# Pool layer's output stage over four PSUM banks, filler matmuls in the router, and rebalanced cache copies

A Trainium2 kernel in raw Bass, reviewed for correctness before it was run.

## The reference

~~~python
import math
import jax, jax.numpy as jnp
from jax import lax
import numpy as np
D_MODEL = 1024
BATCH = 1
SEQ = 256
DEPTH = 2
DEC_BATCH = 8
DEC_SEQ = 1
PAST_LEN = 2048
PAGE_SIZE = 128
N_HEADS = 16
HEAD_DIM = 64
WINDOWS = (128, 512, 2048)
DILATIONS = (1, 4, 16)
N_DGROUPS = 3
BAND = 128
N_BUCKETS = 32
MAX_DISTANCE = 2048
POOL_WINDOWS = (2, 4, 8, 16)
POOL_CH = D_MODEL // 4
POOL_STATE = max(POOL_WINDOWS) - 1
N_EGROUPS = 4
EXPERTS_PER_GROUP = 4
N_EXPERTS = N_EGROUPS * EXPERTS_PER_GROUP
TOP_K = 2
D_EXPERT = D_MODEL // 2
MOE_BLOCK = 1024
N_ATT = (DEPTH + 1) // 2
N_POOL = DEPTH // 2
RMS_EPS = 1e-6
NEG = -1e30
kernel_name = 'hybrid_dilated_pool_hmoe_step'
def rms_norm(x, g):
    xf = x.astype(jnp.float32)
    y = xf * lax.rsqrt(jnp.mean(xf * xf, axis=-1, keepdims=True) + RMS_EPS) * g.astype(jnp.float32)
    return y.astype(x.dtype)
def t5_bucket(dist):
    max_exact = N_BUCKETS // 2
    df = jnp.maximum(dist, max_exact).astype(jnp.float32)
    large = max_exact + (jnp.log(df / max_exact) / math.log(MAX_DISTANCE / max_exact)
                         * (N_BUCKETS - max_exact)).astype(jnp.int32)
    large = jnp.minimum(large, N_BUCKETS - 1)
    return jnp.where(dist < max_exact, dist, large)
def project_qkv(u, w_qkv, q_gain, k_gain):
    b, t, _ = u.shape
    z = jnp.einsum('btd,df->btf', u, w_qkv).reshape(b, t, N_DGROUPS, 3, N_HEADS, HEAD_DIM)
    q = rms_norm(z[:, :, :, 0], q_gain[:, None, :])
    k = rms_norm(z[:, :, :, 1], k_gain[:, None, :])
    return q, k, z[:, :, :, 2]
def softmax_parts(s, valid):
    s = jnp.where(valid, s, NEG)
    m = jnp.max(s, axis=-1, keepdims=True)
    p = jnp.exp(s - m)
    den = jnp.sum(p, axis=-1)
    return p, den, m[..., 0] + jnp.log(den)
def dilated_band(q, k, v, window, dilation, bias_tab):
    b, s_len, h, e = q.shape
    n_step = window // dilation
    n_sub = -(-s_len // dilation)
    nb = -(-n_sub // BAND)
    lp = nb * BAND
    pad = lp * dilation - s_len
    def to_sub(t):
        t = jnp.pad(t, ((0, 0), (0, pad), (0, 0), (0, 0)))
        return t.reshape(b, lp, dilation, h, e).transpose(0, 2, 1, 3, 4).reshape(b, dilation, nb, BAND, h, e)
    def with_prev(t):
        prev = jnp.pad(t[:, :, :-1], ((0, 0), (0, 0), (1, 0), (0, 0), (0, 0), (0, 0)))
        return jnp.concatenate([prev, t], axis=3)
    def from_sub(t):
        t = t.reshape((b, dilation, lp) + t.shape[4:])
        t = jnp.swapaxes(t, 1, 2)
        return t.reshape((b, lp * dilation) + t.shape[3:])[:, :s_len]
    qs = to_sub(q)
    ks = with_prev(to_sub(k))
    vs = with_prev(to_sub(v))
    qi = jnp.arange(BAND)[:, None]
    kj = jnp.arange(2 * BAND)[None, :]
    step = BAND + qi - kj
    blk = jnp.arange(nb)[:, None, None]
    valid = (step >= 0) & (step <= n_step) & ((blk > 0) | (kj >= BAND))
    bias = bias_tab.astype(jnp.float32)[t5_bucket(jnp.maximum(step, 0) * dilation)]
    sc = jnp.einsum('brnqhe,brnkhe->brnhqk', qs, ks, preferred_element_type=jnp.float32) * (HEAD_DIM ** -0.5)
    sc = sc + jnp.transpose(bias, (2, 0, 1))
    p, den, lse = softmax_parts(sc, valid[:, None])
    o = jnp.einsum('brnhqk,brnkhe->brnqhe', p, vs.astype(jnp.float32)) / jnp.moveaxis(den, 3, 4)[..., None]
    return from_sub(o), from_sub(jnp.moveaxis(lse, 3, 4))
def dilated_gather(q, k_ext, v_ext, buf_len, window, dilation, bias_tab):
    t_new = q.shape[1]
    n_step = window // dilation
    steps = jnp.arange(n_step + 1)
    idx = buf_len + jnp.arange(t_new)[:, None] - steps[None, :] * dilation
    valid = idx >= 0
    idx = jnp.maximum(idx, 0)
    kg = k_ext[:, idx]
    vg = v_ext[:, idx]
    bias = bias_tab.astype(jnp.float32)[t5_bucket(steps * dilation)].T
    sc = jnp.einsum('bthe,btmhe->bhtm', q, kg, preferred_element_type=jnp.float32) * (HEAD_DIM ** -0.5)
    sc = sc + bias[:, None, :]
    p, den, lse = softmax_parts(sc, valid)
    o = jnp.einsum('bhtm,btmhe->bthe', p, vg.astype(jnp.float32)) / jnp.swapaxes(den, 1, 2)[..., None]
    return o, jnp.swapaxes(lse, 1, 2)
def merge_groups(outs, lses):
    w = jax.nn.softmax(jnp.stack(lses), axis=0)
    return jnp.sum(w[..., None] * jnp.stack(outs), axis=0)
def attn_prompt(u, w_qkv, q_gain, k_gain, w_o, rel_bias):
    b, t, _ = u.shape
    q, k, v = project_qkv(u, w_qkv, q_gain, k_gain)
    outs, lses, new_kv = [], [], []
    for g, (win, dil) in enumerate(zip(WINDOWS, DILATIONS)):
        tab = rel_bias[:, g * N_HEADS:(g + 1) * N_HEADS]
        o, l = dilated_band(q[:, :, g], k[:, :, g], v[:, :, g], win, dil, tab)
        outs.append(o)
        lses.append(l)
        keep = min(win, t)
        new_kv.append(jnp.stack([k[:, t - keep:, g], v[:, t - keep:, g]], axis=2))
    o = merge_groups(outs, lses).reshape(b, t, N_HEADS * HEAD_DIM).astype(u.dtype)
    return jnp.einsum('btf,fd->btd', o, w_o), new_kv
def attn_sample(u, bufs, w_qkv, q_gain, k_gain, w_o, rel_bias):
    b, t, _ = u.shape
    q, k, v = project_qkv(u, w_qkv, q_gain, k_gain)
    outs, lses, new_kv = [], [], []
    for g, (win, dil) in enumerate(zip(WINDOWS, DILATIONS)):
        buf = bufs[g]
        buf_len = buf.shape[1]
        k_ext = jnp.concatenate([buf[:, :, 0], k[:, :, g].astype(buf.dtype)], axis=1)
        v_ext = jnp.concatenate([buf[:, :, 1], v[:, :, g].astype(buf.dtype)], axis=1)
        tab = rel_bias[:, g * N_HEADS:(g + 1) * N_HEADS]
        o, l = dilated_gather(q[:, :, g], k_ext, v_ext, buf_len, win, dil, tab)
        outs.append(o)
        lses.append(l)
        new_kv.append(jnp.stack([k_ext[:, -buf_len:], v_ext[:, -buf_len:]], axis=2))
    o = merge_groups(outs, lses).reshape(b, t, N_HEADS * HEAD_DIM).astype(u.dtype)
    return jnp.einsum('btf,fd->btd', o, w_o), new_kv
def pool_mix(u_ext, n_out, w, bias, scale):
    bsz, length, _ = u_ext.shape
    uf = u_ext.astype(jnp.float32)
    cs = jnp.concatenate([jnp.zeros_like(uf[:, :1]), jnp.cumsum(uf, axis=1)], axis=1)
    e = jnp.arange(length - n_out, length)
    parts = []
    for gi, win in enumerate(POOL_WINDOWS):
        sl = slice(gi * POOL_CH, (gi + 1) * POOL_CH)
        cg = cs[:, :, sl]
        total = cg[:, e + 1] - cg[:, jnp.maximum(e + 1 - win, 0)]
        cnt = jnp.minimum(win, e + 1).astype(jnp.float32)
        parts.append(total / cnt[None, :, None] - uf[:, length - n_out:, sl])
    z = jnp.stack(parts, axis=2)
    y = jnp.einsum('bngc,gcf->bngf', z, w.astype(jnp.float32)).reshape(bsz, n_out, D_MODEL)
    y = (y + bias.astype(jnp.float32)) * scale.astype(jnp.float32)
    return y.astype(u_ext.dtype)
def route(u, wgr, bgr, wer, ber):
    uf = u.astype(jnp.float32)
    pg = jax.nn.softmax(uf @ wgr.astype(jnp.float32) + bgr.astype(jnp.float32), axis=-1)
    gi = jnp.argmax(pg, axis=-1)
    gw = jnp.max(pg, axis=-1)
    le = (uf @ wer.astype(jnp.float32) + ber.astype(jnp.float32)).reshape(-1, N_EGROUPS, EXPERTS_PER_GROUP)
    le_sel = jnp.take_along_axis(le, gi[:, None, None], axis=1)[:, 0]
    tv, ti = lax.top_k(le_sel, TOP_K)
    pw = jax.nn.softmax(tv, axis=-1) * gw[:, None]
    eid = gi[:, None] * EXPERTS_PER_GROUP + ti
    return jnp.sum(jax.nn.one_hot(eid, N_EXPERTS, dtype=jnp.float32) * pw[..., None], axis=1)
def moe_ffn(h, g_norm, wgr, bgr, wer, ber, wg, wu, wd):
    b, t, d = h.shape
    n = b * t
    u = rms_norm(h, g_norm).reshape(n, d)
    gates = route(u, wgr, bgr, wer, ber).astype(u.dtype)
    def experts(args):
        ub, gb = args
        a = jnp.einsum('td,edf->tef', ub, wg)
        c = jnp.einsum('td,edf->tef', ub, wu)
        hh = jax.nn.silu(a) * c * gb[:, :, None]
        return jnp.einsum('tef,efd->td', hh, wd)
    if n > MOE_BLOCK and n % MOE_BLOCK == 0:
        out = lax.map(experts, (u.reshape(-1, MOE_BLOCK, d), gates.reshape(-1, MOE_BLOCK, N_EXPERTS))).reshape(n, d)
    else:
        out = experts((u, gates))
    return h + out.reshape(b, t, d).astype(h.dtype)
def setup_inputs(seed: int = 0) -> dict:
    key = jax.random.key(seed)
    ks = jax.random.split(key, 24)
    def nrm(k, shape, s=1.0):
        return s * jax.random.normal(k, shape, jnp.float32)
    def gain(k, shape):
        return 1.0 + 0.02 * jax.random.normal(k, shape, jnp.float32)
    qkv_cols = N_DGROUPS * 3 * N_HEADS * HEAD_DIM
    hd = N_HEADS * HEAD_DIM
    return {
        'x_prompt': nrm(ks[0], (BATCH, SEQ, D_MODEL)),
        'x_sample': nrm(ks[1], (DEC_BATCH, DEC_SEQ, D_MODEL)),
        'cache_kv_w128': nrm(ks[2], (N_ATT, DEC_BATCH, min(WINDOWS[0], PAST_LEN), 2, N_HEADS, HEAD_DIM)),
        'cache_kv_w512': nrm(ks[3], (N_ATT, DEC_BATCH, min(WINDOWS[1], PAST_LEN), 2, N_HEADS, HEAD_DIM)),
        'cache_kv_w2048': nrm(ks[4], (N_ATT, DEC_BATCH, min(WINDOWS[2], PAST_LEN), 2, N_HEADS, HEAD_DIM)),
        'state_pool': nrm(ks[5], (N_POOL, DEC_BATCH, POOL_STATE, D_MODEL)),
        'w_qkv': nrm(ks[6], (N_ATT, D_MODEL, qkv_cols), D_MODEL ** -0.5),
        'q_norm': gain(ks[7], (N_ATT, N_DGROUPS, HEAD_DIM)),
        'k_norm': gain(ks[8], (N_ATT, N_DGROUPS, HEAD_DIM)),
        'w_o': nrm(ks[9], (N_ATT, hd, D_MODEL), hd ** -0.5),
        'rel_bias': nrm(ks[10], (N_BUCKETS, N_DGROUPS * N_HEADS), 0.1),
        'attn_norm': gain(ks[11], (N_ATT, D_MODEL)),
        'pool_norm': gain(ks[12], (N_POOL, D_MODEL)),
        'pool_w': nrm(ks[13], (N_POOL, len(POOL_WINDOWS), POOL_CH, POOL_CH), POOL_CH ** -0.5),
        'pool_b': nrm(ks[14], (N_POOL, D_MODEL), 0.01),
        'pool_scale': gain(ks[15], (N_POOL, D_MODEL)),
        'ffn_norm': gain(ks[16], (DEPTH, D_MODEL)),
        'router_group_w': nrm(ks[17], (DEPTH, D_MODEL, N_EGROUPS), D_MODEL ** -0.5),
        'router_group_b': nrm(ks[18], (DEPTH, N_EGROUPS), 0.01),
        'router_expert_w': nrm(ks[19], (DEPTH, D_MODEL, N_EXPERTS), D_MODEL ** -0.5),
        'router_expert_b': nrm(ks[20], (DEPTH, N_EXPERTS), 0.01),
        'w_gate': nrm(ks[21], (DEPTH, N_EXPERTS, D_MODEL, D_EXPERT), D_MODEL ** -0.5),
        'w_up': nrm(ks[22], (DEPTH, N_EXPERTS, D_MODEL, D_EXPERT), D_MODEL ** -0.5),
        'w_down': nrm(ks[23], (DEPTH, N_EXPERTS, D_EXPERT, D_MODEL), D_EXPERT ** -0.5),
    }
def reference(x_prompt, x_sample, cache_kv_w128, cache_kv_w512, cache_kv_w2048, state_pool,
              w_qkv, q_norm, k_norm, w_o, rel_bias, attn_norm, pool_norm, pool_w, pool_b,
              pool_scale, ffn_norm, router_group_w, router_group_b, router_expert_w,
              router_expert_b, w_gate, w_up, w_down):
    hp, hs = x_prompt, x_sample
    kv_p = [[], [], []]
    kv_s = [[], [], []]
    pool_p, pool_s = [], []
    for i in range(DEPTH):
        if i % 2 == 0:
            a = i // 2
            up = rms_norm(hp, attn_norm[a])
            us = rms_norm(hs, attn_norm[a])
            yp, newp = attn_prompt(up, w_qkv[a], q_norm[a], k_norm[a], w_o[a], rel_bias)
            ys, news = attn_sample(us, (cache_kv_w128[a], cache_kv_w512[a], cache_kv_w2048[a]),
                                   w_qkv[a], q_norm[a], k_norm[a], w_o[a], rel_bias)
            for g in range(N_DGROUPS):
                kv_p[g].append(newp[g])
                kv_s[g].append(news[g])
        else:
            p = i // 2
            up = rms_norm(hp, pool_norm[p])
            us = rms_norm(hs, pool_norm[p])
            yp = pool_mix(up, up.shape[1], pool_w[p], pool_b[p], pool_scale[p])
            pool_p.append(up[:, -POOL_STATE:])
            u_ext = jnp.concatenate([state_pool[p].astype(us.dtype), us], axis=1)
            ys = pool_mix(u_ext, us.shape[1], pool_w[p], pool_b[p], pool_scale[p])
            pool_s.append(u_ext[:, -POOL_STATE:])
        hp = hp + yp
        hs = hs + ys
        hp = moe_ffn(hp, ffn_norm[i], router_group_w[i], router_group_b[i], router_expert_w[i],
                     router_expert_b[i], w_gate[i], w_up[i], w_down[i])
        hs = moe_ffn(hs, ffn_norm[i], router_group_w[i], router_group_b[i], router_expert_w[i],
                     router_expert_b[i], w_gate[i], w_up[i], w_down[i])
    new_kv_w128_prompt = jnp.stack(kv_p[0])
    new_kv_w512_prompt = jnp.stack(kv_p[1])
    new_kv_w2048_prompt = jnp.stack(kv_p[2])
    new_pool_prompt = jnp.stack(pool_p)
    new_kv_w128_sample = jnp.stack(kv_s[0])
    new_kv_w512_sample = jnp.stack(kv_s[1])
    new_kv_w2048_sample = jnp.stack(kv_s[2])
    new_pool_sample = jnp.stack(pool_s)
    return (hp, hs, new_kv_w128_prompt, new_kv_w512_prompt, new_kv_w2048_prompt, new_pool_prompt,
            new_kv_w128_sample, new_kv_w512_sample, new_kv_w2048_sample, new_pool_sample)
_drawn_inputs = setup_inputs
def setup_inputs(seed=0):
    import zlib
    import numpy as np
    out = dict(_drawn_inputs(seed))
    spreads = {}
    factors = {'q_norm': 3.537,
     'k_norm': 3.595,
     'attn_norm': 2.818,
     'pool_b': 4.857,
     'pool_scale': 11.793,
     'router_expert_b': 19.989,
     'pool_norm': 2.909,
     'ffn_norm': 5.045,
     'router_group_b': 8.0}
    for name, (base, spread) in spreads.items():
        noise = np.random.default_rng([zlib.crc32(name.encode()), seed]).standard_normal(out[name].shape)
        drawn = base * np.exp(spread * noise) if base else spread * noise
        out[name] = __import__('jax').numpy.asarray(drawn.astype(out[name].dtype))
    for name, factor in factors.items():
        out[name] = (out[name] * factor).astype(out[name].dtype)
    return out
~~~

## The kernel before

This version passed the check below.

Parts that the change does not touch are left out, as marked.

~~~python
from contextlib import ExitStack
import concourse.bass as bass
from concourse import mybir
ALU = mybir.AluOpType
ACT = mybir.ActivationFunctionType
F32 = mybir.dt.float32
I32 = mybir.dt.int32
AX_X = mybir.AxisListType.X
ds = bass.ds
P = 128
DILATIONS = (1, 4, 16)
WINDOWS = (128, 512, 2048)
POOL_WINDOWS = (2, 4, 8, 16)
NEG = -1e30
RMS_EPS = 1e-6
class Chain:
    def __init__(self, eng, sem):
        self.eng, self.sem, self.base, self.k, self.i, self.per = eng, sem, 0, 0, 0, 0
    def __call__(self, instruction):
        instruction.then_inc(self.sem, 1)
        self.k += 1
        self.eng.wait_ge(self.sem, self.i * self.per + (self.base + self.k))
    def enter(self, i, per, first=0):
        self.base += self.k - first * per
        self.k, self.i, self.per = 0, i, per
    def leave(self, end):
        assert self.k == self.per, (self.k, self.per)
        self.base += end * self.per
        self.k, self.i, self.per = 0, 0, 0
def build(nc, x_prompt, x_sample, cache_w128, cache_w512, cache_w2048, state_pool, w_qkv, q_norm,
# ... lines 31 to 34 left out
    _, SEQ, D = x_prompt.shape
    NS = x_sample.shape[0]
    T = SEQ + NS
    KT = D // P
    G = len(WINDOWS)
    NB, GH = rel_bias.shape
    H = GH // G
    HD = D // H
    PAIRS = H // 2
    BH = NS * H
    NE = w_gate.shape[1]
    FT = w_gate.shape[3] // P
    NG = router_group_w.shape[2]
    EPG = NE // NG
    NR = NG + NE
    LAYERS = w_gate.shape[0]
    STATE = state_pool.shape[2]
    BV = 3 * P
    CW = 512
    SLOT = KT * CW
    TPC = CW // P
    NZ = 3 * KT
    NQK = 2 * KT
    CHUNKS = G * NZ // TPC
    caches = (cache_w128, cache_w512, cache_w2048)
    kv_p, kv_s = (kv128_p, kv512_p, kv2048_p), (kv128_s, kv512_s, kv2048_s)
    HALF = NS // 2
    CAP = 64
    NP = NE // 2
    MAX_ROUNDS = LAYERS * NP * -(-T // CAP)
    assert SEQ == 2 * P and BH == P and KT * P == D and LAYERS == 2 and NZ // TPC == 6
    v_dram = nc.dram_tensor("v_of_samples", [G, NS, D], F32, kind="Internal").ap()
    bias_dram = nc.dram_tensor("bias_by_distance", [H, G, BV], F32, kind="Internal").ap()
    with ExitStack() as ctx:
        def sb(name, shape):
            return ctx.enter_context(nc.sbuf_tensor(name, shape, F32))
        def sem(name):
            return ctx.enter_context(nc.semaphore(name))
# ... lines 73 to 82 left out
        NVEC = 6 * KT + 2 * G
# ... lines 84 to 98 left out
        rounds_i = ctx.enter_context(nc.sbuf_tensor("rounds_i", [1, LAYERS * (NP + 1)], I32))
# ... lines 100 to 164 left out
        PAD = POOL_WINDOWS[-1]
        A0 = 2 * SLOT
        pw = cut(A0, (KT, D // 4), region_a)
        inv_count = cut(A0 + 2048, (4, SEQ), region_a)
        state = cut(A0 + 3072, (D,), region_a)
        state_sum = cut(A0 + 4096, (4, NS), region_a)
        ext = cut(A0 + 4128, (2, 2, PAD + SEQ), region_a)
        pool_z = cut(A0 + 5216, (KT, T), region_a)
        pool_tok = cut(A0 + 7328, (D,), region_a)
        ybuf = cut(A0 + 8352, (2, T), region_a)
        zs_tmp = cut(A0 + 8880, (2, NS), region_a)
        wide_ext = cut(A0 + 8896, (2, 2, PAD + SEQ), region_a)
        bank = [ctx.enter_context(nc.psum_tensor(f"bank{n}", [P, 512], F32)) for n in range(8)]
        spread_bank = [bank[n] for n in (2, 3, 6, 7)]
        z_bank = [bank[n] for n in (0, 1, 6, 7)]
        x_landed, ident_landed, vecs_landed = sem("x_landed"), sem("ident_landed"), sem("vecs_landed")
        tri_landed = sem("tri_landed")
        bias_parts_landed, consts_landed = sem("bias_parts_landed"), sem("consts_landed")
        cache_copied = sem("cache_copied")
        ring_full = [sem(f"ring_full{n}") for n in range(6)]
        dve_own, pool_own = sem("dve_own"), sem("pool_own")
        setup_done, vecs_turned, bias_made = sem("setup_done"), sem("vecs_turned"), sem("bias_made")
        bias_copied, bias_stored = sem("bias_copied"), sem("bias_stored")
        x_turned, h_filled = sem("x_turned"), sem("h_filled")
        squares_ready, sums_ready = sem("squares_ready"), sem("sums_ready")
        root_ready, u_ready = sem("root_ready"), sem("u_ready")
        z_ready, zsq_ready, zsum_ready = sem("z_ready"), sem("zsq_ready"), sem("zsum_ready")
        zroot_ready, zn_ready, zn_kept = sem("zroot_ready"), sem("zn_ready"), sem("zn_kept")
# ... lines 193 to 220 left out
        pool_landed, state_summed, pooled = sem("pool_landed"), sem("state_summed"), sem("pooled")
        wide_pooled = sem("wide_pooled")
        pool_y_ready, pool_y_added = sem("pool_y_ready"), sem("pool_y_added")
        pool_turned, pool_tok_ready, pool_sent = sem("pool_turned"), sem("pool_tok_ready"), sem("pool_sent")
        y_turned, y_ready, y_sent = sem("y_turned"), sem("y_ready"), sem("y_sent")
        block = ctx.enter_context(nc.Block())
        BIAS_BANK = (3, 4, 5)
        TILES = G * NZ
        def qk_count(tile):
            return tile // NZ * NQK + tile % NZ
        def tiles_until(count):
            return (count - 1) // NQK * NZ + (count - 1) % NQK + 1
        COPIES = {"first_chunks": 7, "chunk": (3, 3, 3), "last_chunks": 3, "sample_half": (2, 0), "head": (1, 2), "heads_end": 3,
                  "router_0": 7, "pair": (((1, 0, 0), (1, 0, 1)), ((1, 0, 1), (1, 0, 1))), "pool": 14}
        ATTN_G, POOL_G, FFN_G, POOL_B, POOL_S = 0, KT, (2 * KT, 3 * KT), 4 * KT, 5 * KT
        QK_G = 6 * KT
        N_CONSTS = 5 + 2 * LAYERS
        N_ROUTER = 2 * LAYERS
        SENT_PER_G = 4
        RING_KV = CHUNKS // 3
        RING_WO = RING_KV + 2
        qkv_chunks = w_qkv[0].rearrange("(k p) (c n) -> c p k n", p=P, n=CW)
        k_strided = [c[0].rearrange("b (s d) w h e -> b w s d (h e)", d=d)[:, 0, :, 0, :] for c, d in zip(caches, DILATIONS)]
        v_strided = [c[0].rearrange("(b x) (s d) w h e -> x w s b d (h e)", x=2, d=d)[:, 1, :, :, 0, :]
                     for c, d in zip(caches, DILATIONS)]
        expert_w = (w_gate.rearrange("l e (p k) f -> (l e) p k f", p=P),
                    w_up.rearrange("l e (p k) f -> (l e) p k f", p=P),
                    w_down.rearrange("l e (p k) f -> (l e) p k f", p=P))
        SLOTS = ((2, 3, 4), (5, 0, 1))
        FIRST_USES = (RING_WO + 1, RING_WO + 1, RING_WO, 0, 0, 0)
        def by_weight_row(v, n):
            return v.rearrange("t (p k) -> t k p", k=n)
        def norm_sums(pe, n):
            for k in range(KT):
                pe.wait_ge(squares_ready, n * KT + k + 1)
                last = nc.tensor.matmul(bank[7][:, 0:T], ones[:], sq[:, k, :], start=(k == 0), stop=(k == KT - 1))
            last.then_inc(sums_ready, 1)
        def norm_root(act_e, n, h_done, first, per_k=1):
            for k in range(KT):
                act_e.wait_ge(h_done, first + k * per_k)
                nc.scalar.activation(sq[:, k, :], hT[:, k, :], ACT.Square).then_inc(squares_ready, 1)
            act_e.wait_ge(sums_ready, n + 1)
            nc.scalar.activation(rstd[:, 0, :], bank[7][:, 0:T], ACT.Sqrt, bias=epsc[:, 0:1], scale=1.0 / D).then_inc(root_ready, 1)
        def norm_apply(dve, chain, n, gain):
            dve.wait_ge(root_ready, n + 1)
            chain(nc.vector.reciprocal(rstd[:, 1, :], rstd[:, 0, :]))
            for k in range(KT):
                nc.vector.scalar_tensor_tensor(out=uT[:, k, :], in0=hT[:, k, :], scalar=vecs[:, gain + k:gain + k + 1],
                                               in1=rstd[:, 1, :], op0=ALU.mult, op1=ALU.mult).then_inc(u_ready, 1)
        def all_rounds(eng, layer, one_round, pair_start=None, chain=None):
# ... lines 271 to 286 left out
        PIECES = (1, 4, 16)
# ... lines 288 to 293 left out
        ACT_PIECES = (7, 14)
# ... lines 295 to 297 left out
        def _(sp):
            sp.dma_start(x_tok[:, 0:2, :], x_prompt[0].rearrange("(b p) c -> p b c", p=P)).then_inc(x_landed, 16)
            sp.dma_start(x_tok[0:NS, 2, :], x_sample[:, 0, :]).then_inc(x_landed, 16)
            moves_begun = []
            def move_next(count):
                for g, b, n in pieces[len(moves_begun):len(moves_begun) + count]:
                    move(sp, g, b, n)
# ... lines 305 to 318 left out
            for half in range(2):
                for g in range(G):
# ... lines 321 to 325 left out
                    if half == 0 and g < 2:
                        move_next(COPIES["last_chunks"])
                if not half:
                    sp.wait_ge(scored, G * NS)
                    for b in range(4):
                        bias_load(b, b)
                move_next(COPIES["sample_half"][half])
            for s in range(2):
                sp.wait_ge(pv_s_ready, G + s + 1)
# ... lines 335 to 340 left out
            expert(0, 0, 0)
            move_next(3)
            for h in range(4, H):
                sp.wait_ge(biased, h - 3)
                bias_load(h, h % 4)
                move_next(COPIES["head"][h % 2])
            move_next(COPIES["heads_end"])
            sp.wait_ge(biased, H)
            expert(0, 0, 1)
            sp.wait_ge(qk_staged, PAIRS)
            sp.wait_ge(v_staged, PAIRS)
            expert(0, 0, 2)
            expert(1, 1, 0)
            move_next(4)
            sp.wait_ge(wo_ready, KT)
            expert(1, 1, 1)
            expert(1, 1, 2)
            move_next(COPIES["router_0"])
            def next_pair(pair, rounds, copies):
                for what, used, per in ((0, gates_done, 1), (1, ups_done, 1), (2, y_half, 2)):
                    sp.wait_ge(used, rounds * per)
                    for odd in range(2):
                        expert(pair * 2 + odd, odd, what)
                    move_next(copies[what])
            def rounds_at(layer, p):
                at = layer * (NP + 1) + p
                return sp.value_load(rounds_i[0:1, at:at + 1], min_val=1, max_val=MAX_ROUNDS)
            sp.wait_ge(rounds_ready, 1)
            for p in range(1, NP + 1):
                next_pair(p, rounds_at(0, p), COPIES["pair"][0][p % 2])
            move_next(COPIES["pool"])
            sp.wait_ge(rounds_ready, 2)
            for p in range(1, NP):
                next_pair(p + NP, rounds_at(1, p), COPIES["pair"][1][p % 2])
            move_next(len(pieces) - sum(ACT_PIECES) - len(moves_begun))
            for b in range(3):
                sp.wait_ge(y_ready, 2 * (b + 1))
# ... lines 378 to 384 left out
        def _(pool):
# ... lines 386 to 388 left out
            for g in range(G):
# ... lines 390 to 433 left out
                pool.dma_start(kv_s[g][0, :, kv_s[g].shape[2] - 1].rearrange("b w h e -> b w (h e)"),
                               qkv_s[0:NS, 1:3, :]).then_inc(tokens_sent, 16)
            def stage_qk(pair, u):
                one = ds(pair, 1)
                for blk in range(2):
                    nc.gpsimd.tensor_copy(q_st[:, u, :, blk * P:(blk + 1) * P][:, :, ::-1],
                                          qk[:, :, 0, one, blk * P:(blk + 1) * P].rearrange("p g a t -> p (g a) t"))
                nc.gpsimd.tensor_copy(k_st[:, u], qk[:, :, 1, one, 0:SEQ].rearrange("p g a t -> p (g a) t")).then_inc(qk_staged, 1)
            def stage_v(pair, u):
                nc.gpsimd.tensor_copy(v_st[:, u].rearrange("p b (g c) -> p b g c", g=G),
                                      v_tok[:, :, :, ds(pair * P, P)]).then_inc(v_staged, 1)
            pool.wait_ge(tokens_sent, 16 * SENT_PER_G * G + 16)
            for pair in range(2):
# ... lines 447 to 464 left out
            def make_pick(i):
# ... lines 466 to 479 left out
                carry(58)
                nc.gpsimd.tensor_scalar(pair_at[:, 0], pair_at[:, 0], -float(CAP), None, ALU.add).then_inc(shifted, 1)
                pool.wait_ge(shifted, i + 1)
                carry(59)
            def pool_widest():
# ... lines 485 to 495 left out
                chain(nc.gpsimd.tensor_tensor(wide_ext[:, 1 - at, :, PAD:], wide_ext[:, at, :, PAD:],
                                              inv_count[:, gi:gi + 1, :].to_broadcast([P, 2, SEQ]), ALU.mult))
                nc.gpsimd.tensor_tensor(pool_z[:, 2 * gi:2 * gi + 2, 0:SEQ], wide_ext[:, 1 - at, :, PAD:], u2, ALU.subtract).then_inc(wide_pooled, 1)
            pool.wait_ge(consts_landed, 16 * N_CONSTS)
            carry(55).then_inc(place_made, 1)
# ... lines 501 to 506 left out
        def _(ac):
            dma = ac.dma_start
            dma(ident[:], c_ident).then_inc(ident_landed, 16)
            for at, v in ((ATTN_G, attn_norm[0]), (POOL_G, pool_norm[0]), (POOL_B, pool_b[0]), (POOL_S, pool_scale[0])):
                dma(vec_rows[at:at + KT, :], v.rearrange("(k p) -> k p", p=P)).then_inc(vecs_landed, 16)
# ... lines 512 to 570 left out
            def step(i, s, live, behind):
# ... lines 572 to 579 left out
                if s % 2 == 0 and behind >= 4:
                    pair, u = i * 2 + (s // 2 - 2), s // 2 % 2
                    ac.wait_ge(pv_ready, h - 2)
                    for blk in range(2):
                        last = nc.scalar.activation(oT[:, ds(pair, 1), blk * P:(blk + 1) * P],
                                                    bank[6 + u][:, blk * P:(blk + 1) * P][:, ::-1].rearrange("p (a t) -> p a t", a=1), ACT.Copy)
                    last.then_inc(o_copied, 1)
# ... lines 587 to 591 left out
            for s in range(4):
                step(0, s, True, s)
            with ac.Fori(1, H // 4) as i:
                for s in range(4):
                    step(i, s, True, 4)
            step(H // 4, 0, False, H)
            step(H // 4, 2, False, H + 2)
            ac.wait_ge(qk_staged, PAIRS)
            ac.wait_ge(v_staged, PAIRS)
            dma(pw, pool_w[0].rearrange("g (k p) f -> p (g k) f", p=P)).then_inc(pool_landed, 16)
            for gi in range(4):
                dma(inv_count[:, gi, :], c_inv_count[gi:gi + 1, :].to_broadcast([P, SEQ])).then_inc(pool_landed, 16)
            dma(state[0:NS * STATE], state_pool[0].rearrange("b s c -> (b s) c")).then_inc(pool_landed, 16)
            dma(state_sum[0:NS * STATE], c_state_sum).then_inc(pool_landed, 16)
            for layer in range(LAYERS):
                if layer:
                    norm_root(ac, 2, layer_added, 1, per_k=0)
                    for piece in pieces[len(pieces) - ACT_PIECES[1]:]:
                        move(ac, *piece)
                    ac.wait_ge(pool_tok_ready, 1)
                    dma(pool_p[0, 0], pool_tok[0:STATE]).then_inc(pool_sent, 16)
                    dma(pool_s[0, :, STATE - 1, :], pool_tok[STATE:STATE + NS]).then_inc(pool_sent, 16)
                    norm_root(ac, 3, pool_y_added, 1)
                else:
                    norm_root(ac, 1, wo_added, 1)
                    for piece in pieces[len(pieces) - sum(ACT_PIECES):len(pieces) - ACT_PIECES[1]]:
                        move(ac, *piece)
                for b in range(3):
                    n = P if b < 2 else NS
                    for a in range(2):
                        ac.wait_ge(u_turned, 6 * layer + 2 * b + a + 1)
                        nc.scalar.activation(u_tok[0:n, b, a * 512:(a + 1) * 512], bank[2 * b + a][0:n, :], ACT.Copy).then_inc(u_tok_kept, 1)
                for which in range(2):
                    ac.wait_ge(router_arg, 2 * layer + which + 1)
                    v = rt[:, 1, :, 0:NG] if which == 0 else rt[:, 12, :, 0:1]
# ... lines 627 to 650 left out
        def _(dve):
# ... lines 652 to 661 left out
            for k in range(KT):
                dve.wait_ge(x_turned, k + 1)
                vec.tensor_copy(hT[:, k, :], bank[k % 4][:, 0:T]).then_inc(h_filled, 1)
            dve.wait_ge(vecs_turned, 1)
            chain(vec.tensor_copy(vecs[:], bank[6][:, 0:NVEC]))
# ... lines 667 to 677 left out
            for i in range(TILES):
# ... lines 679 to 695 left out
                if b >= 0:
# ... lines 697 to 700 left out
                    vec.tensor_reduce(out=s_keys[:, g, b * H:(b + 1) * H], in_=k_tile.rearrange("p (h e) -> p h e", e=HD),
                                      axis=AX_X, op=ALU.add).then_inc(scored, 1)
            dve.wait_ge(z_turned, TILES)
            dve.wait_ge(zn_kept, G * NQK)
# ... lines 705 to 774 left out
            for m in range(KT):
                dve.wait_ge(wo_ready, m + 1)
                vec.tensor_tensor(hT[:, m, :], bank[m % 2][:, 0:T], hT[:, m, :], ALU.add).then_inc(wo_added, 1)
            def wide(v, n):
                return v.to_broadcast([P, 3, n])
            def router(layer):
# ... lines 781 to 783 left out
                dve.wait_ge(logits_made, 2 * layer + 1)
                vec.tensor_scalar(logits_T[0:NR], bank[6][0:NR, 0:T], brow[:, layer:layer + 1], None, ALU.add).then_inc(logits_biased, 1)
                dve.wait_ge(logits_made, 2 * layer + 2)
                vec.tensor_copy(logits[:, 0:2, :], bank[7][:, 0:2 * NR].rearrange("p (t n) -> p t n", t=2))
# ... lines 788 to 818 left out
                chain(vec.tensor_tensor(r[15][:, :, 0:1], r[14][:, :, 0:1], r[12][:, :, 0:1], ALU.mult))
                vec.tensor_tensor(chosen, r[7], r[10], ALU.add).then_inc(chosen_ready, 1)
                chain(vec.tensor_tensor(r[7], r[7], wide(r[14][:, :, 0:1], NE), ALU.mult))
                chain(vec.tensor_tensor(r[10], r[10], wide(r[15][:, :, 0:1], NE), ALU.mult))
# ... lines 823 to 828 left out
                for b in range(3):
                    last = vec.tensor_tensor(first_pick[:, b, :].rearrange("p (e n) -> p e n", e=2),
                                             slot_no[:].rearrange("p (a n) -> p a n", a=1).to_broadcast([P, 2, CAP]),
                                             position[:, b, 0:2].rearrange("p (e a) -> p e a", a=1).to_broadcast([P, 2, CAP]), ALU.is_equal)
                last.then_inc(first_pick_ready, 1)
                chain(vec.tensor_reduce(out=pair_max, in_=bank[6][:, 128:128 + NE].rearrange("p (n a) -> p n a", a=2), axis=AX_X, op=ALU.max))
                chain(vec.tensor_scalar(pair_rounds, pair_max, float(CAP), 1.0, ALU.is_gt, ALU.add))
                for full in range(2 * CAP, T, CAP):
                    chain(vec.scalar_tensor_tensor(out=pair_rounds, in0=pair_max, scalar=float(full), in1=pair_rounds, op0=ALU.is_gt, op1=ALU.add))
                rf = rounds_f[:, layer, :]
                chain(vec.tensor_copy(rf[:, 0:1], rounds_f[:, 0, NP:]) if layer else vec.memset(rf[:, 0:1], 0.0))
                for p in range(NP):
                    chain(vec.tensor_tensor(rf[:, p + 1:p + 2], rf[:, p:p + 1], pair_rounds[:, p:p + 1], ALU.add))
                vec.tensor_copy(rounds_i[0:1, layer * (NP + 1):(layer + 1) * (NP + 1)], rounds_f[0:1, layer, :]).then_inc(rounds_ready, 1)
            def keep_rows(i):
# ... lines 844 to 848 left out
            def one_round(q, p, layer):
# ... lines 850 to 856 left out
                for m in range(KT):
                    dve.wait_ge(spread, q * KT + (m + 1))
                    vec.tensor_tensor(hT[:, m, :], spread_bank[m % 4][:, 0:T], hT[:, m, :], ALU.add).then_inc(spread_added, 1)
            def experts(layer):
                i = rounds_before(dve, layer) + layer
                keep_rows(i)
                keep_slots(i)
                all_rounds(dve, layer, lambda q, p: one_round(q, p, layer))
                vec.memset(small[:, 62:63], 0.0).then_inc(layer_added, 1)
            norm_apply(dve, chain, 1, FFN_G[0])
            router(0)
            experts(0)
            norm_apply(dve, chain, 2, POOL_G)
            dve.wait_ge(u_ready, 3 * KT)
            dve.wait_ge(pool_landed, 16 * 7)
            chain(vec.memset(ext[:, :, :, 0:PAD], 0.0))
            for gi, win in enumerate(POOL_WINDOWS):
                if gi < len(POOL_WINDOWS) - 1:
                    u2 = uT[:, 2 * gi:2 * gi + 2, 0:SEQ]
                    vec.tensor_copy(ext[:, 0, :, PAD:PAD + 1], u2[:, :, 0:1])
                    chain(vec.tensor_tensor(ext[:, 0, :, PAD + 1:], u2[:, :, 1:], u2[:, :, 0:SEQ - 1], ALU.add))
                    at, sh = 0, 2
                    while sh < win:
                        chain(vec.tensor_tensor(ext[:, 1 - at, :, PAD:], ext[:, at, :, PAD:], ext[:, at, :, PAD - sh:PAD + SEQ - sh], ALU.add))
                        at, sh = 1 - at, sh * 2
                    few = win - 1
                    chain(vec.tensor_tensor(ext[:, 1 - at, :, PAD:PAD + few], ext[:, at, :, PAD:PAD + few],
                                            inv_count[:, gi:gi + 1, 0:few].to_broadcast([P, 2, few]), ALU.mult))
                    vec.tensor_tensor(pool_z[:, 2 * gi:2 * gi + 2, 0:few], ext[:, 1 - at, :, PAD:PAD + few], u2[:, :, 0:few], ALU.subtract)
                    chain(vec.scalar_tensor_tensor(out=pool_z[:, 2 * gi:2 * gi + 2, few:SEQ], in0=ext[:, at, :, PAD + few:], scalar=1.0 / win,
                                                   in1=u2[:, :, few:], op0=ALU.mult, op1=ALU.subtract))
                if gi == 0:
                    dve.wait_ge(state_summed, 1)
                us = uT[:, 2 * gi:2 * gi + 2, SEQ:]
                chain(vec.tensor_tensor(zs_tmp, bank[0][:, 2 * gi * NS:(2 * gi + 2) * NS].rearrange("p (k b) -> p k b", k=2), us, ALU.add))
                vec.scalar_tensor_tensor(out=pool_z[:, 2 * gi:2 * gi + 2, SEQ:], in0=zs_tmp, scalar=1.0 / win, in1=us,
                                         op0=ALU.mult, op1=ALU.subtract).then_inc(pooled, 1)
                dve.wait_ge(pooled, gi + 1)
            for a in range(2):
                dve.wait_ge(pool_turned, a + 1)
                last = vec.tensor_copy(pool_tok[0:STATE + NS, a * 512:(a + 1) * 512], bank[3 + a][0:STATE + NS, :])
            last.then_inc(pool_tok_ready, 1)
            for m in range(KT):
                dve.wait_ge(pool_y_ready, m + 1)
                chain(vec.tensor_scalar(ybuf[:, m % 2, :], bank[1 + m % 2][:, 0:T], vecs[:, POOL_B + m:POOL_B + m + 1],
                                        vecs[:, POOL_S + m:POOL_S + m + 1], ALU.add, ALU.mult))
                vec.tensor_tensor(hT[:, m, :], hT[:, m, :], ybuf[:, m % 2, :], ALU.add).then_inc(pool_y_added, 1)
            norm_apply(dve, chain, 3, FFN_G[1])
            router(1)
            experts(1)
            for b in range(3):
                n = P if b < 2 else NS
                for a in range(2):
                    dve.wait_ge(y_turned, 2 * b + a + 1)
                    vec.tensor_copy(y_tok[0:n, b, a * 512:(a + 1) * 512], bank[2 * b + a][0:n, :]).then_inc(y_ready, 1)
        @block.tensor
        def _(pe):
            mm = nc.tensor.matmul
            pe.wait_ge(ident_landed, 16)
            pe.wait_ge(setup_done, 1)
            pe.wait_ge(x_landed, 32)
            for k in range(KT):
                if k >= 4:
                    pe.wait_ge(h_filled, k - 3)
                for b in range(2):
                    nc.tensor.transpose(bank[k % 4][:, b * P:(b + 1) * P], x_tok[:, b, k * P:(k + 1) * P], ident[:])
                nc.tensor.transpose(bank[k % 4][:, SEQ:T], x_tok[0:NS, 2, k * P:(k + 1) * P], ident[0:NS, 0:NS]).then_inc(x_turned, 1)
            norm_sums(pe, 0)
            pe.wait_ge(vecs_landed, 16 * (5 + 4 * G))
            nc.tensor.transpose(bank[6][:, 0:NVEC], vec_rows[:], ident[0:NVEC, 0:NVEC]).then_inc(vecs_turned, 1)
            pe.wait_ge(bias_parts_landed, 32)
            pe.wait_ge(root_ready, 1)
            for g in range(G):
                last = mm(bank[BIAS_BANK[g]][0:H, 0:BV], tab[:, g * H:(g + 1) * H], bucket_p[0:NB + 1, g, :], start=True, stop=True)
            last.then_inc(bias_made, 1)
            for i in range(TILES + 3):
# ... lines 933 to 948 left out
                if 1 <= i <= TILES and (i - 1) % NZ < NQK:
                    q = qk_count(i - 1)
                    pe.wait_ge(zsq_ready, q + 1)
                    if q >= 2:
                        pe.wait_ge(zroot_ready, q - 1)
                    mm(bank[2 + q % 2][:, 0:T], blockones[:], zsq[:, q % 2, :], start=True, stop=True).then_inc(zsum_ready, 1)
                if i >= 3:
                    n = i - 3
# ... lines 957 to 960 left out
                    if n % NZ >= KT:
                        for b in range(2):
                            nc.tensor.transpose(dst[:, b * P:(b + 1) * P], zn[:, n % 4, b * P:(b + 1) * P], ident[:])
                    nc.tensor.transpose(dst[0:NS, 2 * P:3 * P], zn[:, n % 4, SEQ:T], ident[:]).then_inc(z_turned, 1)
            pe.wait_ge(z_stored, TILES)
            pe.wait_ge(scored, G * NS)
# ... lines 967 to 976 left out
            for g in range(G):
                nc.tensor.transpose(bank[1][:, g * BH:(g + 1) * BH], s_rows[:, g, 0:P], ident[:])
            nc.tensor.transpose(bank[2][0:G * NS, 0:BH], p_newm.rearrange("p g b -> p (g b)"), ident[:]).then_inc(p_turned, 1)
            pe.wait_ge(p_keys_ready, 1)
            for half in range(2):
# ... lines 982 to 1000 left out
            def step(i, s, live, behind):
# ... lines 1002 to 1017 left out
                if 1 <= behind <= H:
                    pe.wait_ge(probs_ready, h)
                    for n in range(3 * G):
                        last = nc.tensor.transpose(bank[3 + n // 4][:, n % 4 * P:(n % 4 + 1) * P], probs[:, (s - 1) % 2, n * P:(n + 1) * P], ident[:])
                    last.then_inc(pt_ready, 1)
                if behind >= 2:
# ... lines 1024 to 1026 left out
                    for g in range(G):
                        mm(bank[6 + u][rows, 0:P], v_st[:, u, 0, g * P + t * HD:g * P + (t + 1) * HD],
                           probsT[:, t, g * P:(g + 1) * P], start=(g == 0), stop=(g == G - 1))
                    for g in range(G):
                        for kb in range(2):
                            n = G + 2 * g + kb
                            last = mm(bank[6 + u][rows, P:2 * P], v_st[:, u, kb, g * P + t * HD:g * P + (t + 1) * HD],
                                      probsT[:, t, n * P:(n + 1) * P], start=(n == G), stop=(n == 3 * G - 1))
                    last.then_inc(pv_ready, 1)
            pe.wait_ge(sample_done, 1)
            for s in range(4):
                step(0, s, True, s)
            with pe.Fori(1, H // 4) as i:
                for s in range(4):
                    step(i, s, True, 4)
            step(H // 4, 0, False, H)
            step(H // 4, 1, False, H + 1)
            pe.wait_ge(o_copied, PAIRS)
            for s in range(2):
                pe.wait_ge(ring_full[s], 16 * (RING_WO + 1))
            for m in range(KT):
                if m >= 2:
                    pe.wait_ge(wo_added, m - 1)
                for f in range(KT):
                    w = slot(f // 4).rearrange("p (k n) -> p k n", k=4)
                    last = mm(bank[m % 2][:, 0:T], w[:, f % 4, m * P:(m + 1) * P], oT[:, f, :], start=(f == 0), stop=(f == KT - 1))
                last.then_inc(wo_ready, 1)
            def router(layer, n_norm):
                pe.wait_ge(router_landed, 16 * N_ROUTER)
                for k in range(KT):
                    pe.wait_ge(u_ready, n_norm * KT + k + 1)
                    last = mm(bank[6][0:NR, 0:T], wr[:, layer, k, :], uT[:, k, :], start=(k == 0), stop=(k == KT - 1))
                last.then_inc(logits_made, 1)
                def turn_u(b):
                    n = P if b < 2 else NS
                    for k in range(KT):
                        last = nc.tensor.transpose(bank[2 * b + k // 4][0:n, k % 4 * P:(k % 4 + 1) * P], uT[:, k, b * P:b * P + n], ident[:])
                        if k % 4 == 3:
                            last.then_inc(u_turned, 1)
                turn_u(0)
                pe.wait_ge(logits_biased, layer + 1)
                for b in range(3):
                    n = P if b < 2 else NS
                    last = nc.tensor.transpose(bank[7][0:n, b * NR:(b + 1) * NR], logits_T[0:NR, b * P:b * P + n], ident[0:NR, 0:NR])
                last.then_inc(logits_made, 1)
                turn_u(1)
                turn_u(2)
                pe.wait_ge(tri_landed, 16)
                pe.wait_ge(chosen_ready, layer + 1)
                sizes = (P, P, NS)
                for b in range(3):
                    out = bank[6][0:sizes[b], 64 + b * NE:64 + (b + 1) * NE]
                    for a in range(b + 1):
                        w = tri if a == b else ones
                        mm(out, w[0:sizes[a], 0:sizes[b]], chosen[0:sizes[a], a, :], start=(a == 0), stop=(a == b))
                for a in range(3):
                    last = mm(bank[6][:, 128:128 + NE], ones[0:sizes[a], :], chosen[0:sizes[a], a, :], start=(a == 0), stop=(a == 2))
                last.then_inc(positions_made, 1)
                pe.wait_ge(u_tok_kept, 6 * layer + 6)
            weights = [(slot(a).rearrange("p (k f) -> p k f", k=KT), slot(b).rearrange("p (k f) -> p k f", k=KT),
                        slot(c).rearrange("p (k f) -> p k f", k=FT)) for a, b, c in SLOTS]
            sizes = (P, P, NS)
            def gather(made):
                for a in range(2):
                    for b in range(3):
                        last = mm(bank[a][:, :], made[0:sizes[b], b, :], u_tok[0:sizes[b], b, a * 512:(a + 1) * 512],
                                  start=(b == 0), stop=(b == 2))
                    last.then_inc(gathered, 1)
            def turn_slots(i):
                pe.wait_ge(rows_dve, i + 1)
                pe.wait_ge(rows_act, i + 1)
                for a in range(2):
                    for k in range(4):
                        last = nc.tensor.transpose(bank[a][:, k * P:(k + 1) * P], by_weight_row(u_rows, KT)[:, 4 * a + k, :], ident[:])
                    last.then_inc(slots_turned, 1)
            def make_place(i):
                pe.wait_ge(slots_dve, i + 1)
                pe.wait_ge(gate_pick_ready, i + 1)
                for b in range(3):
                    last = mm(bank[0][:, b * P:b * P + sizes[b]], pick_gate[0:sizes[b], b, :], ident[0:sizes[b], 0:sizes[b]],
                              start=True, stop=True)
                last.then_inc(place_made, 1)
            def one_round(q, p, layer):
# ... lines 1110 to 1135 left out
                for m in range(KT):
                    if m % 4 == 0:
                        pe.wait_ge(y_copied, q * 2 + (m // 4 + 1))
                    if m >= 4:
                        pe.wait_ge(spread_added, q * KT + (m - 3))
                    mm(spread_bank[m % 4][:, 0:T], y_pair[:, m * P:(m + 1) * P], place, start=True, stop=True).then_inc(spread, 1)
                make_place(ahead)
                pe.wait_ge(spread_added, q * KT + 6)
# ... lines 1144 to 1165 left out
            for k in range(KT):
                last = mm(bank[0][:, k * NS:(k + 1) * NS], state[0:NS * STATE, k * P:(k + 1) * P], state_sum[0:NS * STATE, k // 2, :], start=True, stop=True)
            last.then_inc(state_summed, 1)
            pe.wait_ge(u_ready, 3 * KT)
            for k in range(KT):
                last = nc.tensor.transpose(bank[3 + k // 4][0:STATE + NS, k % 4 * P:(k % 4 + 1) * P], uT[:, k, SEQ - STATE:T], ident[:])
                if k % 4 == 3:
                    last.then_inc(pool_turned, 1)
            for m in range(KT):
                gi, ft = m // 2, m % 2
                pe.wait_ge(pooled, gi + 1)
                if gi == len(POOL_WINDOWS) - 1:
                    pe.wait_ge(wide_pooled, 1)
                if m >= 2:
                    pe.wait_ge(pool_y_added, m - 1)
                for ct in range(2):
                    last = mm(bank[1 + m % 2][:, 0:T], pw[:, 2 * gi + ct, ft * P:(ft + 1) * P], pool_z[:, 2 * gi + ct, :], start=(ct == 0), stop=(ct == 1))
                last.then_inc(pool_y_ready, 1)
            norm_sums(pe, 3)
            router(1, 3)
            experts(1)
            pe.wait_ge(layer_added, LAYERS)
            for b in range(3):
                n = P if b < 2 else NS
                for k in range(KT):
                    last = nc.tensor.transpose(bank[2 * b + k // 4][0:n, k % 4 * P:(k % 4 + 1) * P], hT[:, k, b * P:b * P + n], ident[:])
                    if k % 4 == 3:
                        last.then_inc(y_turned, 1)
def constants():
# ... lines 1195 to 1214 left out
    rank = np.tile(np.concatenate([16 - np.arange(16), np.arange(64)]).astype(np.float32), (P, 1))
    rank = np.concatenate([rank, np.tile(np.eye(16, dtype=np.float32), (ns, 1))], 1)
# ... lines 1217 to 1225 left out
_INS = ['x_prompt', 'x_sample', 'cache_kv_w128', 'cache_kv_w512', 'cache_kv_w2048', 'state_pool', 'w_qkv', 'q_norm',
        'k_norm', 'w_o', 'rel_bias', 'attn_norm', 'pool_norm', 'pool_w', 'pool_b', 'pool_scale', 'ffn_norm',
        'router_group_w', 'router_group_b', 'router_expert_w', 'router_expert_b', 'w_gate', 'w_up', 'w_down']
_OUTS = [(1, 256, 1024), (8, 1, 1024), (1, 1, 128, 2, 16, 64), (1, 1, 256, 2, 16, 64), (1, 1, 256, 2, 16, 64),
         (1, 1, 15, 1024), (1, 8, 128, 2, 16, 64), (1, 8, 512, 2, 16, 64), (1, 8, 2048, 2, 16, 64), (1, 8, 15, 1024)]
def kernel(**inputs):
# ... lines 1232 to 1238 left out
    for name, a in given:
        arrays[f"in_{name}_dram"] = a
        args.append(nc.dram_tensor(f"in_{name}_dram", a.shape, _mybir.dt.from_np(a.dtype), kind="ExternalInput").ap())
    for i, shape in enumerate(_OUTS):
        args.append(nc.dram_tensor(f"out_{i}_dram", shape, _mybir.dt.float32, kind="ExternalOutput").ap())
# ... lines 1244 to 1247 left out
~~~

## The change

The change shortens the pool layer by starting each group's output products while Vector is still pooling the next group, with four PSUM banks in rotation instead of two. ScalarE takes the squares for the next norm before it sends the pool state. TensorE runs short identity products while it would otherwise wait in the router, so that its clock stays up. The background cache copies on the sync queue are spread differently to suit the new timing.

~~~diff
--- before.py
+++ after.py
@@ -176,8 +176,9 @@
         wide_ext = cut(A0 + 8896, (2, 2, PAD + SEQ), region_a)
         bank = [ctx.enter_context(nc.psum_tensor(f"bank{n}", [P, 512], F32)) for n in range(8)]
         spread_bank = [bank[n] for n in (2, 3, 6, 7)]
         z_bank = [bank[n] for n in (0, 1, 6, 7)]
+        pool_bank = [bank[n] for n in (1, 2, 5, 6)]
         x_landed, ident_landed, vecs_landed = sem("x_landed"), sem("ident_landed"), sem("vecs_landed")
         tri_landed = sem("tri_landed")
         bias_parts_landed, consts_landed = sem("bias_parts_landed"), sem("consts_landed")
         cache_copied = sem("cache_copied")
@@ -229,10 +230,10 @@
         def qk_count(tile):
             return tile // NZ * NQK + tile % NZ
         def tiles_until(count):
             return (count - 1) // NQK * NZ + (count - 1) % NQK + 1
-        COPIES = {"first_chunks": 7, "chunk": (3, 3, 3), "last_chunks": 3, "sample_half": (2, 0), "head": (1, 2), "heads_end": 3,
-                  "router_0": 7, "pair": (((1, 0, 0), (1, 0, 1)), ((1, 0, 1), (1, 0, 1))), "pool": 14}
+        COPIES = {"first_chunks": 7, "chunk": (3, 3, 3), "last_chunks": 3, "sample_half": (2, 0), "head": (1, 2), "heads_end": 4,
+                  "router_0": 6, "pair": (((1, 0, 0), (1, 0, 1)), ((1, 0, 1), (1, 0, 1))), "pool": 10}
         ATTN_G, POOL_G, FFN_G, POOL_B, POOL_S = 0, KT, (2 * KT, 3 * KT), 4 * KT, 5 * KT
         QK_G = 6 * KT
         N_CONSTS = 5 + 2 * LAYERS
         N_ROUTER = 2 * LAYERS
@@ -350,9 +351,9 @@
             sp.wait_ge(qk_staged, PAIRS)
             sp.wait_ge(v_staged, PAIRS)
             expert(0, 0, 2)
             expert(1, 1, 0)
-            move_next(4)
+            move_next(5)
             sp.wait_ge(wo_ready, KT)
             expert(1, 1, 1)
             expert(1, 1, 2)
             move_next(COPIES["router_0"])
@@ -607,12 +608,12 @@
                 if layer:
                     norm_root(ac, 2, layer_added, 1, per_k=0)
                     for piece in pieces[len(pieces) - ACT_PIECES[1]:]:
                         move(ac, *piece)
+                    norm_root(ac, 3, pool_y_added, 1)
                     ac.wait_ge(pool_tok_ready, 1)
                     dma(pool_p[0, 0], pool_tok[0:STATE]).then_inc(pool_sent, 16)
                     dma(pool_s[0, :, STATE - 1, :], pool_tok[STATE:STATE + NS]).then_inc(pool_sent, 16)
-                    norm_root(ac, 3, pool_y_added, 1)
                 else:
                     norm_root(ac, 1, wo_added, 1)
                     for piece in pieces[len(pieces) - sum(ACT_PIECES):len(pieces) - ACT_PIECES[1]]:
                         move(ac, *piece)
@@ -865,8 +866,14 @@
                 vec.memset(small[:, 62:63], 0.0).then_inc(layer_added, 1)
             norm_apply(dve, chain, 1, FFN_G[0])
             router(0)
             experts(0)
+            def add_pool_y(first, end):
+                for m in range(first, end):
+                    dve.wait_ge(pool_y_ready, m + 1)
+                    chain(vec.tensor_scalar(ybuf[:, m % 2, :], pool_bank[m % 4][:, 0:T], vecs[:, POOL_B + m:POOL_B + m + 1],
+                                            vecs[:, POOL_S + m:POOL_S + m + 1], ALU.add, ALU.mult))
+                    vec.tensor_tensor(hT[:, m, :], hT[:, m, :], ybuf[:, m % 2, :], ALU.add).then_inc(pool_y_added, 1)
             norm_apply(dve, chain, 2, POOL_G)
             dve.wait_ge(u_ready, 3 * KT)
             dve.wait_ge(pool_landed, 16 * 7)
             chain(vec.memset(ext[:, :, :, 0:PAD], 0.0))
@@ -891,17 +898,15 @@
                 chain(vec.tensor_tensor(zs_tmp, bank[0][:, 2 * gi * NS:(2 * gi + 2) * NS].rearrange("p (k b) -> p k b", k=2), us, ALU.add))
                 vec.scalar_tensor_tensor(out=pool_z[:, 2 * gi:2 * gi + 2, SEQ:], in0=zs_tmp, scalar=1.0 / win, in1=us,
                                          op0=ALU.mult, op1=ALU.subtract).then_inc(pooled, 1)
                 dve.wait_ge(pooled, gi + 1)
+                if 1 <= gi <= 2:
+                    add_pool_y(2 * gi - 2, 2 * gi)
+            add_pool_y(4, 8)
             for a in range(2):
                 dve.wait_ge(pool_turned, a + 1)
                 last = vec.tensor_copy(pool_tok[0:STATE + NS, a * 512:(a + 1) * 512], bank[3 + a][0:STATE + NS, :])
             last.then_inc(pool_tok_ready, 1)
-            for m in range(KT):
-                dve.wait_ge(pool_y_ready, m + 1)
-                chain(vec.tensor_scalar(ybuf[:, m % 2, :], bank[1 + m % 2][:, 0:T], vecs[:, POOL_B + m:POOL_B + m + 1],
-                                        vecs[:, POOL_S + m:POOL_S + m + 1], ALU.add, ALU.mult))
-                vec.tensor_tensor(hT[:, m, :], hT[:, m, :], ybuf[:, m % 2, :], ALU.add).then_inc(pool_y_added, 1)
             norm_apply(dve, chain, 3, FFN_G[1])
             router(1)
             experts(1)
             for b in range(3):
@@ -1050,10 +1055,14 @@
                 for f in range(KT):
                     w = slot(f // 4).rearrange("p (k n) -> p k n", k=4)
                     last = mm(bank[m % 2][:, 0:T], w[:, f % 4, m * P:(m + 1) * P], oT[:, f, :], start=(f == 0), stop=(f == KT - 1))
                 last.then_inc(wo_ready, 1)
+            def keep_busy(out, products):
+                for _ in range(products):
+                    mm(out, ident[:], ones[:].rearrange("p (a n) -> p a n", a=1).to_broadcast([P, 2, P]), start=True, stop=True)
             def router(layer, n_norm):
                 pe.wait_ge(router_landed, 16 * N_ROUTER)
+                keep_busy(bank[5][:, 0:2 * P], 5)
                 for k in range(KT):
                     pe.wait_ge(u_ready, n_norm * KT + k + 1)
                     last = mm(bank[6][0:NR, 0:T], wr[:, layer, k, :], uT[:, k, :], start=(k == 0), stop=(k == KT - 1))
                 last.then_inc(logits_made, 1)
@@ -1071,8 +1080,9 @@
                 last.then_inc(logits_made, 1)
                 turn_u(1)
                 turn_u(2)
                 pe.wait_ge(tri_landed, 16)
+                keep_busy(bank[7][:, P:3 * P], 8)
                 pe.wait_ge(chosen_ready, layer + 1)
                 sizes = (P, P, NS)
                 for b in range(3):
                     out = bank[6][0:sizes[b], 64 + b * NE:64 + (b + 1) * NE]
@@ -1175,12 +1185,12 @@
                 gi, ft = m // 2, m % 2
                 pe.wait_ge(pooled, gi + 1)
                 if gi == len(POOL_WINDOWS) - 1:
                     pe.wait_ge(wide_pooled, 1)
-                if m >= 2:
-                    pe.wait_ge(pool_y_added, m - 1)
+                if m >= 4:
+                    pe.wait_ge(pool_y_added, m - 3)
                 for ct in range(2):
-                    last = mm(bank[1 + m % 2][:, 0:T], pw[:, 2 * gi + ct, ft * P:(ft + 1) * P], pool_z[:, 2 * gi + ct, :], start=(ct == 0), stop=(ct == 1))
+                    last = mm(pool_bank[m % 4][:, 0:T], pw[:, 2 * gi + ct, ft * P:(ft + 1) * P], pool_z[:, 2 * gi + ct, :], start=(ct == 0), stop=(ct == 1))
                 last.then_inc(pool_y_ready, 1)
             norm_sums(pe, 3)
             router(1, 3)
             experts(1)
~~~

## The check

The check is the build for the chip, then a run in the instruction-level simulator with its race detector on. The run must end, and the outputs must be finite and agree with the reference within bounds. The ways it can end:

A. it passes
B. a data race: two accesses to the same memory (SBUF, PSUM or DRAM) that nothing orders, a PSUM bank conflict among them
C. a semaphore race: a wait that different increments can meet, or an increment or clear that is not ordered with a wait and can change what the wait sees
D. deadlock or hang: instructions wait on each other for ever, whether the build finds the cycle, the simulator stops, or the run times out
E. NaN or inf turns up in an output or on the way
F. wrong values: finite, but they differ from the reference by more than the check allows
G. a read of memory that was never written or still holds another tile's data, or an access out of bounds
H. the build refuses the kernel: no space, an operand or instruction that the hardware rules do not allow, or a check of the builder such as low-precision accumulation
I. the chip stops the program with an error

## The review, before the run

**Filler into bank 7 (least trusted).** `keep_busy(bank[7][:, P:3 * P], 8)` runs after `turn_u(2)` and before `pe.wait_ge(chosen_ready, layer + 1)`.
- Bank 7 then holds the turned logits, 3 × NR = 60 columns. Vector reads them with `vec.tensor_copy(logits[:, 0:2, :], bank[7][:, 0:2 * NR]...)` after `logits_made`.
- PE's last wait on Vector is `logits_biased`, which comes before those transposes. No semaphore therefore orders the logits read before the filler.
- The bytes are disjoint: columns 128 to 383 against 0 to 59. `start=True` clears written-bits, not data, and nothing accumulates there, so the values are safe.
- The Trainium skill's page "PSUM — Partial Sum Buffer" says that a PE write and a Vector read of one bank and quadrant collide even on different columns, if simultaneous.
- Sixteen transposes stand between the logits and the filler, against a 40-column copy and probably one more short one, so overlap in time is unlikely.
- A detector that wants ordering per bank would report this. One that compares bytes or actual overlap would not.

**Filler into bank 5.**
- In layer 0 the last reader is the copy into `probsT`, which the last PV products needed, so PE has already waited for it.
- In layer 1 the last reader is the pool addition for m=6. `norm_sums(pe, 3)` precedes the router. It needs eight squares, and the eighth needs `pool_y_added` ≥ 8. The read is ordered through ScalarE.
- `turn_u(2)` rewrites bank 5 later on the same engine.

**Filler operands.** `ident` and `ones` are 128 × 128 and long since ready. The moving operand is [P, 2, P] with a zero step and the output is [P, 256]. The element counts agree and fit one bank. The different rank is a small build risk.

**Pool bank rotation.** The banks are 1, 2, 5, 6 for m % 4, so m and m+4 share one.
- `pe.wait_ge(pool_y_added, m - 3)` makes m=4 wait for 1 and m=7 wait for 4. Each increment follows the chained `tensor_scalar` that read the bank.
- Banks 0 (state sums), 3 and 4 (turned pool rows) and 7 (norm sums) are avoided.
- Bank 6 was last read by the spread additions. These precede `layer_added`, which PE follows through norm 2.
- Bank 5 was free once `u_tok_kept` and the expert rounds' own waits, partly not shown, had passed.

**Deadlock.**
- After gi=1 Vector waits for `pool_y_ready` 1 and 2, which need only `pooled` ≥ 1.
- After gi=2 it waits for 3 and 4, which need `pooled` ≥ 2.
- m=4..7 need additions 1..4, all done before `add_pool_y(4, 8)`, plus `pooled` 3 and 4 and `wide_pooled`.
- No wait points forward. The calls cover 0–2, 2–4 and 4–8, so `pool_y_added` still totals 8.

**Early change of hT.** Norm 2 has finished reading `hT`: Vector waits for `u_ready` at 3 × KT and ScalarE's squares fed `root_ready`. Nothing in the pool stage reads `hT` otherwise.

**ScalarE order.** `norm_root(ac, 3, ...)` needs eight additions and PE's fourth norm sum, neither of which depends on the pool-state send. Vector copies `pool_tok` before `norm_apply(dve, chain, 3, ...)`, so `pool_tok_ready` arrives without waiting for ScalarE.

**Reuse of uT and banks 3 and 4.** `norm_apply(dve, chain, 3, ...)` still follows the `pool_turned` waits. It also follows `wide_pooled` through `pool_y_ready` 7 and 8. PE rewrites banks 3 and 4 only after `u_ready` of norm 3, which follows the `pool_tok` copies in Vector's order.

**Buffers.** `ybuf`, `ext`, `pool_z`, `pool_tok` and `zs_tmp` have disjoint offsets, so interleaving the additions with pooling overwrites nothing.

**Copies.** The changes are +1, +1, −1 and −4. The last `move_next(len(pieces) - sum(ACT_PIECES) - len(moves_begun))` takes the remaining pieces, three more than before, so each piece moves once and the total increments stay the same.

**Numerics.** The arithmetic of each element is unchanged, and no filler result is read.

The bank 7 sharing is the one suspicion not closed by a wait. Disjoint columns and a wide gap in time favour a pass.

Chances: A 0.55, B 0.33, C 0.01, D 0.03, E 0.01, F 0.02, G 0.01, H 0.03, I 0.01.

Forecast: A

## The result

The version failed with a data race.

~~~text
PsumBankConflict: PSUM bank conflict (core 0): DVE READ(bank7) and the earlier PE WRITE(bank7) both use PSUM bank 7, partitions 0-31, and nothing orders them: the earlier instruction is PE instruction #1403 and engine DVE is only synchronized with PE instructions through #1385. Two engines may not access one 2048-byte PSUM bank within the same 32-partition quadrant at the same time, reads included and whether or not their bytes overlap (here partitions 0-127 on PE and 0-127 on DVE): the bank is one single-ported RAM per partition and the hardware does not arbitrate. On trn2 the NEFF runs to completion and NRT reports TRAINIUM_NC_ERROR_TYPE_PSUM_COLLISION (NRT_EXEC_COMPLETED_WITH_ERR, code 1004), a colliding read can return corrupted data and a colliding Activation or DVE write is mostly dropped; measured for every pairing of a PE write, an Activation read or write and a DVE read or write in one block, clean across quadrants and across banks. Order the two with a semaphore wait, or put them on different banks. (neuron-cc's scheduler fences such pairs, in a pass concourse does not run; Tile serializes the accesses to each PSUM bank.)
Prior Instruction I-5131 :  PE Matmult out=[dt.float32@bank7_set+128:[[512, 128], [1, 256]]] in=[dt.float32@ones_set:[[128, 128], [0, 2], [1, 128]], dt.float32@ident_set:[[128, 128], [1, 128]]] start_tensor_calc=True stop_tensor_calc=True tile_size=(128, 128) tile_position=(0, 0) 
Current Instruction I-2902 : DVE TensorCopy wait:S[logits_made]>=2 out=[dt.float32@scratch_set+7200:[[10752, 128], [1, 40]]] in=[dt.float32@bank7_set:[[512, 128], [1, 40]]] 
~~~

## The repair

A later version passed the same check. Against the failing version:

~~~diff
--- before.py
+++ after.py
@@ -1075,19 +1075,19 @@
                 turn_u(0)
                 pe.wait_ge(logits_biased, layer + 1)
                 for b in range(3):
                     n = P if b < 2 else NS
                     last = nc.tensor.transpose(bank[7][0:n, b * NR:(b + 1) * NR], logits_T[0:NR, b * P:b * P + n], ident[0:NR, 0:NR])
                 last.then_inc(logits_made, 1)
                 turn_u(1)
                 turn_u(2)
                 pe.wait_ge(tri_landed, 16)
-                keep_busy(bank[7][:, P:3 * P], 8)
+                keep_busy(bank[6][:, 0:2 * P], 8)
                 pe.wait_ge(chosen_ready, layer + 1)
                 sizes = (P, P, NS)
                 for b in range(3):
                     out = bank[6][0:sizes[b], 64 + b * NE:64 + (b + 1) * NE]
                     for a in range(b + 1):
                         w = tri if a == b else ones
                         mm(out, w[0:sizes[a], 0:sizes[b]], chosen[0:sizes[a], a, :], start=(a == 0), stop=(a == b))
                 for a in range(3):
                     last = mm(bank[6][:, 128:128 + NE], ones[0:sizes[a], :], chosen[0:sizes[a], a, :], start=(a == 0), stop=(a == 2))
~~~

## Why

**The fault.** In `router`, TensorE turns the biased logits into bank 7, at columns from 0, and raises `logits_made` with `last.then_inc(logits_made, 1)`. It then runs `turn_u(1)`, `turn_u(2)` and `pe.wait_ge(tri_landed, 16)`. The changed version adds `keep_busy(bank[7][:, P:3 * P], 8)` there, ahead of `pe.wait_ge(chosen_ready, layer + 1)`.

Vector reads bank 7 with `vec.tensor_copy(logits[:, 0:2, :], bank[7][:, 0:2 * NR]...)` once `logits_made` allows it. With NR = 20 that read covers 40 columns, the `[1, 40]` of the message. The filler writes 256 columns from column 128, the `bank7_set+128` and `[1, 256]` of the message. No byte is shared, but both touch bank 7 on partitions 0 to 127.

**What was ordered.**
- The wait on `logits_made` orders the transposes before Vector's read. It says nothing about what TensorE does afterwards.
- For the filler to follow the read, TensorE must wait, directly or through another engine, on something that Vector raises after it. TensorE's last wait on Vector before the filler is `logits_biased`, which Vector raises before the read.
- `turn_u` waits on nothing, and `tri_landed` tells TensorE nothing about Vector.
- The next wait on Vector is `chosen_ready`, which Vector raises after the read. It stands one line too late.

So read and filler are free against each other. The message says this from Vector's side: DVE is synchronized with PE through #1385, and the filler product it names is #1403. The gap of 18 fits the sixteen transposes of `turn_u(1)` and `turn_u(2)` and then the filler. Whether the `tri_landed` wait has a number of its own, and so which of the eight products this is, is not shown. The copy carries `S[logits_made]>=2`, which is `2 * layer + 2` for layer 0. Layer 1 runs the same code and has the same gap.

**The repair.** One line changes: the filler goes to `bank[6][:, 0:2 * P]`. Vector's read of the raw logits in bank 6 is the `tensor_scalar` that raises `logits_biased`. TensorE has passed `pe.wait_ge(logits_biased, layer + 1)` before the filler, so that read is complete.

The next content of bank 6 is the positions and counts, written by TensorE itself after the filler. Each of those groups opens with `start=True`, so the filler's data is overwritten and not added to. Vector's read of the counts follows `positions_made` by its place in the code, though the wait itself is in lines left out.

Bank 7 meanwhile keeps the turned logits until TensorE has passed `chosen_ready`. The order is now real, so the repair cures the fault.

**What has no part in it.** The four pool banks, the split `add_pool_y`, the moved `norm_root`, the `move_next` counts and the first filler in bank 5 stand unchanged in the passing version.

**Not settled.** The message calls the filler the earlier access but does not show whether the two overlapped in simulated time.

## On a chip

It could do harm: the Trainium skill's page "PSUM — Partial Sum Buffer" reports that a TensorE write and a Vector read in one bank and quadrant at once raise a collision error even on disjoint columns, and that the read mostly returns wrong data. Here that could corrupt the router's logits in a run where the two coincide. No run on a chip is shown.

## The review in hindsight

The review found the exact pair, the missing wait and the rule that separate columns do not help, then forecast a pass. The step that went wrong is "Sixteen transposes stand between the logits and the filler, against a 40-column copy and probably one more short one, so overlap in time is unlikely." It treated distance on TensorE's own queue as if it made sure that Vector's read came first. The message even calls the filler the earlier of the two accesses.

The review also left open whether the checker wants order or overlap, with "One that compares bytes or actual overlap would not", and leaned to the kinder reading. The check has a race detector, and its outcome B is worded as two accesses to the same memory "that nothing orders, a PSUM bank conflict among them", which asks for order and not for overlap.

The code already showed the absence: between the second `last.then_inc(logits_made, 1)` of `router` and `keep_busy(bank[7][:, P:3 * P], 8)` TensorE has no wait on Vector, and `chosen_ready` is waited for one line later. Bank 6, whose reader `logits_biased` had already covered, was there for comparison.

The checks of the pool banks, the bank 5 filler and the copy counts held up: those lines are unchanged in the version that passed.

## What to carry to other kernels

When filler or warm-up matmuls are added, treat each output as a real write to its whole PSUM bank: find the last access to that bank by each other engine, and the wait on the writing engine that proves it done. Unused columns do not separate two engines in one bank and quadrant. A count of instructions in between is not an order; if the proving wait comes after the filler, look for a bank whose earlier accesses an earlier wait already covers, and check too that it holds no data still needed, no open accumulation group whose written-bits `start=True` would clear, and no later access by another engine left unordered.
